# A change to a kernel

A Trainium2 kernel in raw Bass. Each change is traced through the code before it is run; then its result is given, and at the end why.

## The inputs

From the reference program:

~~~python
D_MODEL = 1024
BATCH = 1
SEQ = 512
DEPTH = 2
DEC_BATCH = 8
DEC_SEQ = 1
PAST_LEN = 2048
PAGE_SIZE = 128
N_MIXERS = 2
NSA_HEADS = 16
NSA_KV_HEADS = 4
HEAD_DIM = 64
NSA_GROUP = NSA_HEADS // NSA_KV_HEADS
NSA_Q = NSA_HEADS * HEAD_DIM
NSA_KV = NSA_KV_HEADS * HEAD_DIM
NSA_IN = NSA_Q + 6 * NSA_KV + 3 * NSA_HEADS
BLOCK = 64
TOP_BLOCKS = 16
N_LOCAL_BLOCKS = 2
WINDOW = 512
QUERY_BLOCK = 16
FORCE_SCORE = 1e4
HGRN_HEADS = 8
HGRN_DK = D_MODEL // HGRN_HEADS
HGRN_DV = D_MODEL // HGRN_HEADS
HGRN_CHUNK = 64
N_BUCKETS = 32
MAX_DISTANCE = 1024
D_FF = ((8 * D_MODEL + 3 * 256 - 1) // (3 * 256)) * 256
N_NSA = (DEPTH + 1) // 2
N_HGRN = DEPTH // 2
kernel_name = "nsa_hgrn2_hybrid_step"
_drawn_inputs = setup_inputs
def setup_inputs(seed: int = 0) -> dict:
    key = jax.random.key(seed)
    ks = jax.random.split(key, 24)
    n_pages = PAST_LEN // PAGE_SIZE
    n_used = DEC_BATCH * n_pages
    pool = n_used + (n_used + 3) // 4
    win_buf = min(WINDOW, PAST_LEN)
    nrm = jax.random.normal
    f32 = jnp.float32
    page_table = jax.random.permutation(ks[0], pool)[:n_used].reshape(DEC_BATCH, n_pages).astype(jnp.int32)
    return {
        "x_prompt": nrm(ks[1], (BATCH, SEQ, D_MODEL), f32),
        "x_sample": nrm(ks[2], (DEC_BATCH, DEC_SEQ, D_MODEL), f32),
        "cache_cmp_kv": nrm(ks[3], (N_NSA, pool, PAGE_SIZE, 2, NSA_KV_HEADS, HEAD_DIM), f32),
        "cache_slc_kv": nrm(ks[4], (N_NSA, pool, PAGE_SIZE, 2, NSA_KV_HEADS, HEAD_DIM), f32),
        "state_win_kv": nrm(ks[5], (N_NSA, DEC_BATCH, win_buf, 2, NSA_KV_HEADS, HEAD_DIM), f32),
        "state_hgrn": 0.5 * nrm(ks[6], (N_HGRN, DEC_BATCH, HGRN_HEADS, HGRN_DK, HGRN_DV), f32),
        "page_table": page_table,
        "norm_w": 1.0 + 0.05 * nrm(ks[7], (DEPTH, 4, D_MODEL), f32),
        "nsa_w_in": nrm(ks[8], (N_NSA, D_MODEL, NSA_IN), f32) * D_MODEL ** -0.5,
        "nsa_w_out": nrm(ks[9], (N_NSA, NSA_Q, D_MODEL), f32) * NSA_Q ** -0.5,
        "nsa_cmp_pe": 0.1 * nrm(ks[10], (N_NSA, 2, BLOCK, HEAD_DIM), f32),
        "nsa_cmp_w1": nrm(ks[11], (N_NSA, 2, BLOCK * HEAD_DIM, HEAD_DIM), f32) * (BLOCK * HEAD_DIM) ** -0.5,
        "nsa_cmp_w2": nrm(ks[12], (N_NSA, 2, HEAD_DIM, HEAD_DIM), f32) * HEAD_DIM ** -0.5,
        "rel_bias": 0.5 * nrm(ks[13], (N_BUCKETS, NSA_HEADS), f32),
        "hgrn_w_in": nrm(ks[14], (N_HGRN, D_MODEL, 4 * D_MODEL), f32) * D_MODEL ** -0.5,
        "hgrn_w_out": nrm(ks[15], (N_HGRN, D_MODEL, D_MODEL), f32) * D_MODEL ** -0.5,
        "hgrn_norm_w": 1.0 + 0.05 * nrm(ks[16], (N_HGRN, HGRN_DV), f32),
        "hgrn_lb_logits": nrm(ks[17], (DEPTH, HGRN_HEADS * HGRN_DK), f32),
        "ffn_w_gu": nrm(ks[18], (DEPTH, D_MODEL, 2 * D_FF), f32) * D_MODEL ** -0.5,
        "ffn_w_down": nrm(ks[19], (DEPTH, D_FF, D_MODEL), f32) * D_FF ** -0.5,
    }
def setup_inputs(seed=0):
    import zlib
    import numpy as np
    out = dict(_drawn_inputs(seed))
    spreads = {}
    factors = {}
    for name, (base, spread) in spreads.items():
        noise = np.random.default_rng([zlib.crc32(name.encode()), seed]).standard_normal(out[name].shape)
        drawn = base * np.exp(spread * noise) if base else spread * noise
        out[name] = __import__('jax').numpy.asarray(drawn.astype(out[name].dtype))
    for name, factor in factors.items():
        out[name] = (out[name] * factor).astype(out[name].dtype)
    return out
~~~

## The kernel

This version passes the check below. Parts that the changes do not touch are left out, as marked.

~~~python
import math
from contextlib import ExitStack
import numpy as np
import concourse.bass as bass
from concourse import mybir
F32 = mybir.dt.float32
F32R = mybir.dt.float32r
I32 = mybir.dt.int32
ALU = mybir.AluOpType
ACT = mybir.ActivationFunctionType
AX = mybir.AxisListType.X
P = 128
D_MODEL = 1024
KC = D_MODEL // P
SEQ = 512
NB = 8
T = SEQ + NB
TH = T // 2
# ... lines 19 to 33 left out
HH = 8
NSA_UNITS = 21
HGRN_UNITS = 32
EPS = 1e-6
# ... lines 38 to 43 left out
FINE = (0, 1, 2, 4, 8, 16)
HEAD_TILES = 3
class Seq:
    def __init__(self, eng, sem, base=0):
        self.eng, self.sem, self.base, self.n = eng, sem, base, 0
    def __call__(self, ins):
        ins.then_inc(self.sem, 1)
        self.n += 1
        return self.n
    def wait(self, n=None):
        self.eng.wait_ge(self.sem, self.base + (self.n if n is None else n))
    def link(self, ins):
        self(ins)
        self.wait()
# ... lines 58 to 60 left out
        sb = lambda n, s, d=F32: ctx.enter_context(nc.sbuf_tensor(n, s, d))
        sem = lambda n: ctx.enter_context(nc.semaphore(n))
# ... lines 63 to 66 left out
        self.ident = sb("ident", [P, P])
        self.ones = sb("ones", [P, P])
# ... lines 69 to 73 left out
        self.psum_free = [sem(f"unit_evacuated{s}") for s in range(RING)]
        self.loads = [0] * RING
        self.done = [0] * RING
        self.freed = [1] * RING
def pairs(ap):
    return ap.rearrange("p (h t) -> p h t", h=2)
# ... lines 80 to 101 left out
def linear(c, name, w, n_units, subs, kcs, src, evac, nxt, scale=None, beside=None, norm=None, early=None, late=None, work=None, unrolled=False, first=None, start=0):
    nc = c.nc
    tiles = n_units * subs
    loops, rest = tiles // RING, tiles % RING
    per = 2 if work is not None else RING // subs
    base_load, base_done, base_free = list(c.loads), list(c.done), list(c.freed)
    cut_here = not isinstance(src, tuple)
    with ExitStack() as ctx:
# ... lines 110 to 116 stand in the diff
            xh, xl = [ctx.enter_context(nc.sbuf_tensor(f"{name}_x_{n}", [P, kcs, T], F32R)) for n in ("hi", "lo")]
            x_hi, x_lo = [nc.alloc_semaphore(f"{name}_x_{n}_cut") for n in ("hi", "lo")]
        else:
            xh, xl = src
        post, ssq, y, sq = norm or (None, None, None, None)
        means = (norm is not None) + (post is not None)
        if norm is not None:
            summed, inverse, rooted, scaled, squared, added, own_done = [nc.alloc_semaphore(f"{name}_{n}") for n in
                ("token_sums", "inverse_means", "roots", "scaled", "squares", "squares_added", "chain")]
            x_new = [nc.alloc_semaphore(f"{name}_x_new{j}") for j in range(2)]
        block = ctx.enter_context(nc.Block())
        def rounds(eng, cut, first_done=None, tail=None):
# ... lines 129 to 147 left out
            for s in range(rest):
# ... lines 149 to 168 stand in the diff
        def ready(eng, j, i):
# ... lines 170 to 177 left out
        def _(sp):
# ... lines 179 to 208 left out
        def _(act):
            def cut(i, s):
                act.wait_ge(c.loaded[s], i * 16 + 16 * base_load[s])
                slot_free(act, i, s)
                act.activation(wh[:, s % 2, 0:kcs * P], c.ring[:, s, 0:kcs * P], ACT.Copy).then_inc(c.hi_cut[s], 1)
            def cut_source():
                if post is not None:
                    root(1)
                for k in range(kcs):
# ... lines 218 to 221 left out
                    if norm is not None:
                        if k >= 2:
                            act.wait_ge(added, k - 1)
                        act.activation(sq[:, k % 2, :], src[:, k, :], ACT.Square).then_inc(squared, 1)
            def root(n):
                act.wait_ge(inverse, n)
# ... lines 228 to 234 stand in the diff
                dve.wait_ge(c.loaded[s], i * 16 + 16 * base_load[s])
                slot_free(dve, i, s)
                dve.wait_ge(c.hi_cut[s], i + (base_done[s] + 1))
                dve.tensor_tensor(wl[:, s % 2, 0:kcs * P], c.ring[:, s, 0:kcs * P], wh[:, s % 2, 0:kcs * P].bitcast(F32),
                                  ALU.subtract).then_inc(c.lo_cut[s], 1)
            def cut_source():
# ... lines 241 to 265 left out
            def tail():
                if post is not None:
                    dve.wait_ge(scaled, kcs)
                dve.wait_ge(added, kcs)
                inverse_mean(ps[2])
                dve.wait_ge(rooted, means)
# ... lines 272 to 278 left out
                                             ALU.subtract).then_inc(x_lo, 1)
# ... lines 280 to 286 stand in the diff
                for k in range(1, kcs, 2):
                    pool.wait_ge(scaled, k + 1)
                    pool.tensor_tensor(src[:, k, :], src[:, k, :], y[:, 1, :], ALU.add).then_inc(x_new[1], 1)
                    pool.wait_ge(x_new[1], k // 2 + 1)
            if first is not None:
                first.gpsimd(pool)
            (rounds if work is None else rounds_beside)(pool, None)
        @block.tensor
        def _(pe):
# ... lines 296 to 326 left out
            def add_squares(k):
                pe.wait_ge(squared, k + 1)
                token_sums(ps[2], sq[:, k % 2, :], k == 0, k == kcs - 1).then_inc(added, 1)
# ... lines 330 to 335 left out
            for s in range(max(start, 1), RING):
                if s == 2 and norm is not None:
                    pe.wait_ge(inverse, means)
                one(s, 0)
# ... lines 340 to 345 stand in the diff
                        one(s, i)
# ... lines 347 to 353 left out
def evac_nsa(c, HT):
    def evac(eng, ps, j, i, ready):
        if eng is not c.nc.vector or j is None:
            return
        n = i * RING + j
        ready(eng, j, i)
        eng.tensor_tensor(pairs((c.XW[:, n, :] if n < KC else HT[:, n - KC, :])), ps[j][:, :, 0:TH], pairs(c.rstd[:, :]),
                          ALU.mult).then_inc(c.psum_free[j], 1)
# ... lines 362 to 393 left out
COLS = [slice(h * TH, (h + 1) * TH) for h in range(2)]
class Crossing:
    def __init__(self, c, name, Y, post_w, scale, xs, bank, sq, ssq, by_pool):
        sem = lambda n: c.nc.alloc_semaphore(f"{name}_{n}")
# ... lines 398 to 406 stand in the diff
        pool.wait_ge(self.squared, x + 1)
        pool.wait_ge(self.added, x + 1)
        pool.tensor_tensor(total, total, new, ALU.add).then_inc(self.added, 1)
    def sums(self, pe, h, x):
        pe.wait_ge(self.added, x + 1)
        pe.matmul(self.bank[:, h, 0:TH], self.c.ones[:, :], self.ssq[:, COLS[h]], start=True, stop=True)\
          .then_inc(self.summed, 1)
# ... lines 414 to 417 left out
    def post_mean(self, dve, own, h):
        dve.wait_ge(self.summed, h + 1)
        self.mean(dve, own, h)
    def root(self, act, n, t):
        act.wait_ge(self.inverse, n)
        act.activation(self.c.rstd[:, t], self.c.rstd[:, t], ACT.Sqrt).then_inc(self.rooted, 1)
# ... lines 424 to 437 left out
    def cut(self, act, h, k):
        t = COLS[h]
        act.wait_ge(self.x_new, h * KC + k + 1)
        act.activation(self.xs[0][:, k, t], self.c.X[:, k, t], ACT.Copy, scale=self.scale[:, k:k + 1]).then_inc(self.x_hi, 1)
# ... lines 442 to 446 left out
    def square(self, act, h, k, buffers):
        n = h * KC + k
# ... lines 449 to 454 stand in the diff
        pe.matmul(self.bank[:, h, 0:TH], self.c.ones[:, :], self.sq[:, n % buffers, :], start=k == 0, stop=k == KC - 1)\
          .then_inc(self.x_added, 1)
class Layer:
    PRE = 3
    ROUNDS = 2 * FF // RING
    DOWN = 6 * RING
    def __init__(self, c, name, w, nxt, post_w, scale, hidden, xs, ws, sq, ssq, ps, x_ready=None, out=None):
        nc = c.nc
        sem = lambda n: nc.alloc_semaphore(f"{name}_{n}")
        self.c, self.w, self.nxt, self.hidden, self.xs, self.ps, self.sq, self.x_ready, self.out_y = \
            c, w, nxt, hidden, xs, ps, sq, x_ready, out
        self.ws = ws
        self.loads, self.done, self.freed = list(c.loads), list(c.done), list(c.freed)
# ... lines 468 to 479 left out
        self.end = Crossing(c, f"{name}_end", c.XW, post_w[1], scale[1], xs, ps[3], sq, ssq,
                            [list(range(1, KC)), list(range(1, KC)) if out is None else list(range(1, KC, 2))])
# ... lines 482 to 484 left out
        self.evac = evac_swiglu(c, hidden[0], hidden[1], a_t, g_t, (self.silu, sem("hidden_made"), self.used_h))
# ... lines 486 to 489 left out
        self.base_down = 2 + self.ROUNDS
# ... lines 491 to 499 left out
        evac, ready, ps, done = self.evac, self.ready, self.ps, self.done
# ... lines 501 to 545 left out
    def scalar(self, act):
        c, ps, Y, mid, end = self.c, self.ps, self.c.XW, self.mid, self.end
        def cut(n, slot, at=None, kcs=KC):
            s = n % RING if at is None else at[1]
            if at is None:
                act.wait_ge(c.loaded[s], 16 * (self.loads[s] + 2 + n // RING))
            else:
                act.wait_ge(c.loaded[s], at[0] * 16 + 16 * (self.loads[s] + 2))
            act.activation(self.w_hi[slot][:, 0:kcs * P], c.ring[:, s, 0:kcs * P], ACT.Copy).then_inc(c.hi_cut[s], 1)
# ... lines 555 to 618 left out
        for n in range(self.DOWN + 2):
# ... lines 620 to 631 left out
                down_out(n // 2 - 1, 0)
# ... lines 633 to 644 stand in the diff
            end.root(act, 1, COLS[0])
        if self.nxt is None:
            return
# ... lines 648 to 658 stand in the diff
        own, own_end = Seq(dve, mid.chain), Seq(dve, end.chain)
        def cut(n, slot, at=None, kcs=KC):
            s = n % RING if at is None else at[1]
            if at is None:
                dve.wait_ge(c.hi_cut[s], self.done[s] + 3 + n // RING)
            else:
                dve.wait_ge(c.hi_cut[s], at[0] + (self.done[s] + 3))
            dve.tensor_tensor(self.w_lo[slot][:, 0:kcs * P], c.ring[:, s, 0:kcs * P],
                              self.w_hi[slot][:, 0:kcs * P].bitcast(F32), ALU.subtract).then_inc(c.lo_cut[s], 1)
# ... lines 668 to 705 left out
        dve.wait_ge(mid.x_added, 2 * KC)
        own.link(dve.tensor_scalar(pairs(c.rstd[:, :]), mid.bank[:, :, 0:TH], 1.0 / D_MODEL, EPS, ALU.mult, ALU.add))
        dve.reciprocal(c.rstd[:, :], c.rstd[:, :]).then_inc(mid.inverse, 1)
        dve.wait_ge(mid.rooted, 3)
# ... lines 710 to 715 stand in the diff
            if n == 0:
                self.evac(dve, self.ps, RING - 1, self.ROUNDS - 1, self.ready)
            if n == 17:
                end.post_mean(dve, own_end, 0)
            if n == 18:
                dve.wait_ge(end.rooted, 1)
                dve.wait_ge(self.down_half_out, RING)
                for j in range(RING):
                    dve.wait_ge(c.psum_free[j], self.freed[j] + self.base_down + 1)
            if 18 <= n < 22:
                for k in (2 * n - 36, 2 * n - 35):
                    end.update(dve, own_end, 0, k)
# ... lines 728 to 737 stand in the diff
        if self.nxt is None:
# ... lines 739 to 743 left out
        for k in range(KC):
            end.rest(dve, 1, k)
            if k + 3 < KC:
# ... lines 747 to 753 stand in the diff
            if half is None:
                mid.add(pool, n, pairs(ssq[:, :]), self.mq[n % 2])
# ... lines 756 to 780 left out
        for u in range(RING, 8):
            end.add(pool, u, ssq[:, COLS[0]], self.sq[:, u % 2, :])
        pool.wait_ge(self.down_half_out, RING)
# ... lines 784 to 789 stand in the diff
    def tensor(self, pe):
        c, ps, mid, end, done, freed = self.c, self.ps, self.mid, self.end, self.done, self.freed
# ... lines 792 to 808 left out
        def gate_up(bank, slot, halves=(0, 1), first=None, each=None):
            for k in range(KC):
                if first is not None:
                    pe.wait_ge(first.x_lo, halves[0] * KC + k + 1)
                mm = products(bank, slot, self.xs, k, k, halves, k == 0, k == KC - 1)
                if each is not None:
                    each(k)
            return mm
        def down(n, halves=(0, 1)):
# ... lines 818 to 820 left out
            for k in range(SUBK):
# ... lines 822 to 824 left out
                mm = products(ps[u % RING], n % 2, self.hidden, k, x, halves, sub == 0 and k == 0, sub == 1 and k == SUBK - 1)
# ... lines 826 to 833 stand in the diff
            pe.wait_ge(c.psum_free[n], freed[n])
# ... lines 835 to 884 left out
        if self.nxt is None:
# ... lines 886 to 905 stand in the diff
PAGES_A_CHUNK = 16
# ... lines 907 to 910 left out
class Attention:
    def __init__(self, c, ctx, HT, kcT, vcS, arena):
        nc = c.nc
        sb = lambda n, s: ctx.enter_context(nc.sbuf_tensor(n, s, F32))
# ... lines 915 to 924 left out
        self.gates = sb("sample_gates", [P, 3])
# ... lines 926 to 934 left out
        ps = [ctx.enter_context(nc.psum_tensor(f"row_ps{j}", [P, 512], F32)) for j in range(2)]
        made, moved = [nc.alloc_semaphore(f"row_{n}") for n in ("products", "scaled")]
        oh_in = nc.alloc_semaphore("row_onehot_loaded")
        block = ctx.enter_context(nc.Block())
        @block.sync
        def _(sp):
            sp.dma_start(oh, d["onehot_rows"][:, 0]).then_inc(oh_in, 16)
            sp.dma_start(tabs[:, :], d["tabs"]).then_inc(oh_in, 16)
            for dst, src in loaded[1]:
                sp.dma_start(dst, d[src]).then_inc(loaded[0], 16)
            for s in range(RING):
                load_tile(sp, c, d["nsa_w_in"], s, s, KC)
            sp.wait_ge(loaded[0], 16 * len(loaded[1]))
        @block.scalar
        def _(act):
            act.wait_ge(moved, 2)
            act.dma_start(d["bias_scratch"], R).then_inc(row_out, 16)
        @block.gpsimd
        def _(pool):
            pool.memset(c.ones[:, :], 1.0)
            for s in range(RING):
                pool.sem_inc(c.psum_free[s], 1)
        @block.tensor
        def _(pe):
            pe.wait_ge(oh_in, 32)
            for j in range(2):
                pe.matmul(ps[j][0:16, :], tabs[:, 0:16], oh[:, j * 512:(j + 1) * 512], start=True, stop=True)\
                  .then_inc(made, 1)
        @block.vector
        def _(dve):
            for j in range(2):
                dve.wait_ge(made, j + 1)
                dve.tensor_scalar(R[:, j * 512:(j + 1) * 512], ps[j][0:16, :], HD ** 0.5, None, ALU.mult).then_inc(moved, 1)
# ... lines 968 to 975 left out
        sem = lambda n: nc.alloc_semaphore(f"cmp_{n}")
# ... lines 977 to 995 left out
        second, moved, own_done = sem("second_products"), sem("rep_ready"), sem("chain")
        pairs_ready, cleared, kc_ready = sem("prompt_pairs_ready"), sem("keys_cleared"), sem("keys_diagonal")
        gated, gates_turned, gates_out, gate_saved, gates_in = [sem(n) for n in
            ("gates", "gates_turned", "gates_copied", "sample_gates_saved", "sample_gates_loaded")]
# ... lines 1000 to 1006 left out
        block = ctx.enter_context(nc.Block())
# ... lines 1008 to 1042 left out
        def _(pool):
            for g in range(2, NCH):
                load_chunk(pool, g, 1)
# ... lines 1046 to 1232 left out
    turns = [0, 1, 3, 6]
# ... lines 1234 to 1237 left out
def attention(c, d, at):
# ... lines 1239 to 1246 left out
        sem = lambda n: nc.alloc_semaphore(f"pa_{n}")
        sb = lambda n, s: ctx.enter_context(nc.sbuf_tensor(f"pa_{n}", s, F32))
# ... lines 1249 to 1254 left out
        qz, acc_w, O = carve(free, 0, 512), carve(free, 512, 512), carve(free, 1024, 2, 2 * P)
# ... lines 1256 to 1264 left out
        total = sb("sample_total", [P, 2])
# ... lines 1266 to 1281 left out
        block = ctx.enter_context(nc.Block())
# ... lines 1283 to 1501 left out
        def _(pool):
            pool.wait_ge(at.slot_in[slot_of(0)], loads(0))
            pool.dma_start(at.slots[slot_of(0)][P - 1:P, :, 2 * P:4 * P], at.Vnew[:, 2 * P:4 * P]).then_inc(v_patched, 16)
            for s in range(STEPS):
                pool.wait_ge(scale_ready, s + 1)
                for h in range(2):
                    for k, i, col, w in units(s, h):
                        ins = pool.tensor_scalar(E[h][s % 4][:, col:col + w], E[h][s % 4][:, col:col + w], sc[:, k:k + 1], None,
                                                 ALU.mult)
                    ins.then_inc(weighted[h], 1)
# ... lines 1512 to 1661 left out
            own.wait()
# ... lines 1663 to 1675 stand in the diff
        self.prod = two("decay_products", [P, SEQ])
        self.sig, self.A, self.kt = sb("sigmoid_q", [P, T]), sb("A", [P, SEQ]), sb("ke_tok", [P, SEQ])
# ... lines 1678 to 1682 left out
        self.state = [sb(f"state{j}", [P, NB, P]) for j in range(3)]
        self.vb = two("v_spread", [P, NB, P])
        self.fs, self.ks, self.qs = [sb(n, [P, HH, NB]) for n in ("f_sample", "k_sample", "q_sample")]
        self.lg, self.mx, self.lb, self.om = sb("logits", [P, 2, HH]), sb("max", [P, HH]), sb("lb", [P, HH]), sb("one_minus_lb", [P, HH])
        self.const_in, self.cleared, self.lb_shifted, self.lb_exp, self.chain = [sem(n) for n in
            ("constants", "cleared", "lb_shifted", "lb_exp", "chain")]
        self.f_sig, self.f_made, self.k_made, self.q_sig, self.q_made, self.q_sampled, self.q_first, self.products = [sem(n) for n in
            ("f_sigmoid", "f_made", "k_made", "q_sigmoid", "q_made", "q_sampled", "q_decayed", "decay_products")]
        self.level, self.q_up, self.k_up = sems("level"), sems("q_up"), sems("k_up")
        self.v_turned, self.v_out, self.ke_turned, self.ke_out, self.placed = [sem(n) for n in
            ("v_turned", "v_copied", "ke_turned", "ke_copied", "A_placed")]
        self.near_done, self.state_made, self.state_done, self.out_made, self.out_copied = [sem(n) for n in
            ("near_picked", "state_products", "states", "outputs", "outputs_copied")]
        self.v_saved, self.sampled, self.decayed, self.stepped, self.s_out_made, self.s_out_copied = [sem(n) for n in
            ("v_saved", "v_spread", "state_decayed", "state_stepped", "sample_outputs", "sample_outputs_copied")]
        self.v_in = [sem(f"v_spread{j}_loaded") for j in range(2)]
# ... lines 1699 to 1706 stand in the diff
        b = a.rearrange("p (n two m) -> p n two m", two=2, m=m)
# ... lines 1708 to 1715 left out
    def heads(self, n):
        tile = n - 1
        return tile // HEAD_TILES, tile % HEAD_TILES
    def evac(self, eng, ps, j, i, ready):
        c = self.c
        if eng is not c.nc.vector or j is None:
            return
        n = i * 2 + j
        ready(eng, j, i)
        if n < HEAD_TILES * HH:
            h, kind = n // HEAD_TILES, n % HEAD_TILES
            dst = (self.f, self.q, self.v)[kind][h % 2][:, :]
            if h >= 2 and kind == 0:
                eng.wait_ge(self.k_up[0], h - 1)
            if h >= 2 and kind == 2:
                eng.wait_ge(self.v_saved, 16 * (h - 1))
                eng.wait_ge(self.v_turned, h - 1)
        else:
            dst = self.gate[:, n - HEAD_TILES * HH, :]
        eng.tensor_tensor(pairs(dst), ps[j][:, :, 0:TH], pairs(c.rstd[:, :]), ALU.mult).then_inc(c.psum_free[j], 1)
# ... lines 1736 to 1771 left out
    def scalar(self, act, n):
        c = self.c
        period, phase = self.heads(n)
        hb, hc, hs = period - 1, period - 2, period - 3
# ... lines 1776 to 1778 left out
        if phase == 0:
# ... lines 1780 to 1784 left out
            if 0 <= hc < HH:
# ... lines 1786 to 1807 left out
                act.activation(self.kt[:, :], self.turns, ACT.Copy).then_inc(self.ke_out, 1)
        if phase == 1:
            if period < HH:
# ... lines 1811 to 1817 stand in the diff
                self.evacuated(act, HEAD_TILES * period + 1)
                if period:
                    act.wait_ge(self.q_made, period)
                act.activation(self.sig[:, :], self.q[period % 2][:, :], ACT.Sigmoid).then_inc(self.q_sig, 1)
# ... lines 1822 to 1827 left out
            if 0 <= hc < HH:
                act.wait_ge(self.out_made, hc + 1)
                act.activation(c.XW[:, hc, 0:SEQ], self.O, ACT.Copy).then_inc(self.out_copied, 1)
# ... lines 1831 to 1843 stand in the diff
            self.raise_keys(pool, hb, 1)
# ... lines 1845 to 1907 left out
    def vector(self, dve, n):
        period, phase = self.heads(n)
        hb, hc = period - 1, period - 2
        if n == 1:
# ... lines 1912 to 1917 stand in the diff
            if 0 <= hc < HH:
                self.pick(dve, hc, self.B1, (4, 5))
# ... lines 1920 to 1981 left out
    def near_level(self, pe, h, x, queries):
        bank, K = (self.B0, self.B1)[x // 4], self.K[h % 2]
        for i in range(TILES):
            for b in range(4):
                t = slice(i * P + 32 * b, i * P + 32 * b + 32)
                mm = pe.matmul(bank[32 * b:32 * b + 32, x % 4 * P + 32 * i:x % 4 * P + 32 * i + 32], K[:, t], queries[:, t],
                               start=True, stop=True, skip_group_check=True)
        return mm
# ... lines 1990 to 1996 stand in the diff
        is_b, is_c, is_s = [0 <= h < HH for h in (hb, hc, hs)]
        if at == 0:
# ... lines 1999 to 2011 left out
            if is_c:
                self.risen(pe, hc, 5)
                K, Q = self.K[hc % 2], self.Q[hc % 2]
# ... lines 2015 to 2042 left out
        if at == 3:
            if is_b:
                self.risen(pe, hb, 2)
# ... lines 2046 to 2062 stand in the diff
                self.near_level(pe, hb, 5, self.Q[hb % 2]).then_inc(self.level[4], 1)
            if is_c:
                pe.wait_ge(self.state_done, hc + 1)
# ... lines 2066 to 2074 left out
        if at == 5 and is_b:
            self.risen(pe, hb, 4)
            K, Q = self.K[hb % 2], self.Q[hb % 2]
            for i in range(TILES):
                for b in (0, 2):
                    s = i * P + 32 * b
# ... lines 2081 to 2140 stand in the diff
        c.pages = top.enter_context(nc.sbuf_tensor("pages", [1, NB * PAGES], I32))
        onw = top.enter_context(nc.sbuf_tensor("hgrn_norm_w", [P, 1], F32))
        loaded = top.enter_context(nc.semaphore("setup_loaded"))
        c.x_in = top.enter_context(nc.semaphore("x_reloaded"))
        c.XW = top.enter_context(nc.sbuf_tensor("mixer_out", [P, KC, T], F32))
        def layer(i, ctx, banks, w_mix, nxt, scale, x_ready=None, out=None):
            f32r = lambda n, s: ctx.enter_context(nc.sbuf_tensor(f"layer{i}_{n}", s, F32R))
            ps = [banks.enter_context(nc.psum_tensor(f"layer{i}_ps{j}", [P, 2, 512], F32)) for j in range(RING)]
            xs = [f32r(f"x_{n}", [P, KC, T]) for n in ("hi", "lo")]
            ws = [f32r(f"w_{n}", [P, 2, SUBK * P]) for n in ("hi", "lo")]
            sq = ctx.enter_context(nc.sbuf_tensor(f"layer{i}_squares", [P, 3, TH], F32))
            with ExitStack() as inner:
                hidden = [inner.enter_context(nc.sbuf_tensor(f"layer{i}_h_{n}", [P, FF, T], F32R)) for n in ("hi", "lo")]
                return Layer(c, f"layer{i}", [w_mix, d[f"w_gu{i}"], d[f"w_down{i}"]], nxt, (c.nw[:, i, 1], c.nw[:, i, 3]),
                             scale, hidden, xs, ws, sq, ssq, ps, x_ready, out)
        with ExitStack() as nsa:
            nsa.enter_context(nc.cleanup_on_exit())
            sb = lambda n, s: nsa.enter_context(nc.sbuf_tensor(n, s, F32))
            HT = sb("HT", [P, NSA_UNITS - KC, T])
# ... lines 2160 to 2186 left out
            with nc.sbuf_tensor("nsa_in_sq", [P, 2, T], F32) as sq:
# ... lines 2188 to 2193 left out
        ssq = top.enter_context(nc.sbuf_tensor("squares_summed", [P, T], F32))
        with ExitStack() as hg:
            hg.enter_context(nc.cleanup_on_exit())
            banks = hg.enter_context(ExitStack())
# ... lines 2198 to 2209 stand in the diff
            block = last.enter_context(nc.Block())
            block.sync(stage.sync)
# ... lines 2212 to 2326 left out
~~~

## The check

Each version is built for the chip and then run in the instruction-level simulator with its race detector on. The run must end, and the outputs must be finite and agree with the reference within bounds. A version can fail by a data race, a semaphore race, a deadlock, NaN or inf, wrong values, a read of memory that it has not written, or a refusal by the build. The simulator fills memory that was never written with NaN and refuses most reads of bytes that still belong to an earlier tile. The race detector takes semaphore waits and drains, with what follows from them, as order. Queue order serves between TensorE's matmuls and transposes, except in the row-tile case below; on another engine it does not order a compute instruction's write after an earlier compute instruction's read, whatever the distance. It also counts as data races, when nothing orders them, two engines on one PSUM bank and 32-partition quadrant, reads included; two matmuls from different row tiles of one tiling mode into one bank and quadrant; and two Pool instructions in which different Q7 cores both read or both write the same 16 partitions, the cores being counted from each operand's start partition. A wait on an engine's compute instruction covers its earlier compute instructions. Most reads of SBUF or PSUM bytes last written under another tensor's name are refused, padding included.

## Change 1, to the kernel above

~~~diff
--- before.py
+++ after.py
@@ -110,7 +110,7 @@
         ps = first.ps if first is not None else \
             [ctx.enter_context(nc.psum_tensor(f"{name}_ps{j}", [P, 2, 512], F32)) for j in range(per)]
         if work is not None:
-            work.use_banks([ps[2 + j // 2][:, j % 2, :] for j in range(4)])
+            work.use_banks(ps[2:4])
         wh, wl = first.ws if first is not None else \
             [ctx.enter_context(nc.sbuf_tensor(f"{name}_w_{n}", [P, 2, kcs * P], F32R)) for n in ("hi", "lo")]
         if cut_here:
@@ -149,20 +149,25 @@
                 step(loops, s)
             r, q = (loops, rest - 1) if rest else (loops - 1, RING - 1)
             evac(eng, ps, q // subs, r, ready)
-        def rounds_beside(eng, cut, first_done=None, tail=None):
+        def rounds_beside(eng, cut):
             hook = {nc.scalar: work.scalar, nc.vector: work.vector, nc.gpsimd: work.gpsimd}[eng]
             for n in range(tiles + 2):
-                if cut is not None and start <= n < tiles:
+                if n == 0:
+                    continue
+                if cut is not None and start < n < tiles:
                     cut(n // RING, n % RING)
-                if n == 0:
-                    if first_done is not None:
-                        first_done()
+                if n == 1:
+                    if eng is nc.vector:
+                        first.rooted(eng)
+                    if cut is not None:
+                        cut(0, start)
+                    work.evac(eng, ps, 0, 0, tile_used)
+                    hook(eng, n)
                     continue
-                if n == 1 and tail is not None and norm is not None:
-                    tail()
                 hook(eng, n)
                 if n <= tiles:
                     work.evac(eng, ps, (n - 1) % per, (n - 1) // per, tile_used)
+            hook(eng, tiles + 2)
         def tile_used(eng, j, i):
             n = i * per + j
             eng.wait_ge(c.tile_done[n % RING], n // RING + (base_done[n % RING] + 1))
@@ -228,7 +233,10 @@
                 act.activation(c.rstd[:, :], c.rstd[:, :], ACT.Sqrt).then_inc(rooted, 1)
             if first is not None:
                 first.scalar(act)
-            (rounds if work is None else rounds_beside)(act, cut, cut_source if cut_here else None, lambda: root(means))
+            if work is None:
+                rounds(act, cut, cut_source if cut_here else None, lambda: root(means))
+            else:
+                rounds_beside(act, cut)
         @block.vector
         def _(dve):
             def cut(i, s):
@@ -280,7 +288,10 @@
             own = Seq(dve, own_done) if norm is not None else None
             if first is not None:
                 first.vector(dve)
-            (rounds if work is None else rounds_beside)(dve, cut, cut_source if cut_here else None, tail)
+            if work is None:
+                rounds(dve, cut, cut_source if cut_here else None, tail)
+            else:
+                rounds_beside(dve, cut)
         @block.gpsimd
         def _(pool):
             if post is not None:
@@ -340,6 +351,7 @@
             if work is not None:
                 for n in range(RING, tiles):
                     one(n % RING, n // RING)
+                work.spread_out(pe)
             elif loops > 1:
                 for i in repeat(pe, 1, loops, unrolled):
                     for s in range(RING):
@@ -398,9 +410,9 @@
         self.c, self.Y, self.post_w, self.scale, self.xs = c, Y, post_w, scale, xs
         self.bank, self.sq, self.ssq, self.by_pool = bank, sq, ssq, by_pool
         self.squared, self.added, self.summed, self.inverse, self.rooted, self.y_scaled, self.x_new, self.x_hi, self.x_lo, \
-            self.x_squared, self.x_added, self.chain = [sem(n) for n in
+            self.x_squared, self.x_added, self.pre_summed, self.chain = [sem(n) for n in
             ("mixer_squares", "mixer_squares_added", "token_sums", "inverse_means", "roots", "y_scaled", "x_new", "x_hi_cut",
-             "x_lo_cut", "x_squares", "x_squares_added", "chain")]
+             "x_lo_cut", "x_squares", "x_squares_added", "next_token_sums", "chain")]
     def clear(self, pool):
         pool.memset(self.ssq[:, :], 0.0).then_inc(self.added, 1)
     def add(self, pool, x, total, new):
@@ -449,6 +461,20 @@
         if n >= buffers:
             act.wait_ge(self.x_added, n - buffers + 1)
         act.activation(self.sq[:, n % buffers, :], self.c.X[:, k, COLS[h]], ACT.Square).then_inc(self.x_squared, 1)
+    def gather(self, pool, k):
+        pool.wait_ge(self.x_squared, k + 1)
+        total = self.ssq[:, COLS[0]]
+        if k == 1:
+            pool.wait_ge(self.summed, 1)
+            pool.tensor_tensor(total, self.sq[:, 0, :], self.sq[:, 1, :], ALU.add).then_inc(self.x_added, 2)
+        else:
+            pool.wait_ge(self.x_added, k)
+            pool.tensor_tensor(total, total, self.sq[:, k % 2, :], ALU.add).then_inc(self.x_added, 1)
+    def gathered(self, pe):
+        pe.wait_ge(self.x_added, KC)
+        pe.wait_ge(self.inverse, 1)
+        pe.matmul(self.bank[:, 0, 0:TH], self.c.ones[:, :], self.ssq[:, COLS[0]], start=True, stop=True)\
+          .then_inc(self.pre_summed, 1)
     def add_squares(self, pe, h, k, buffers):
         n = h * KC + k
         pe.wait_ge(self.x_squared, n + 1)
@@ -633,12 +659,15 @@
             self.chores(act, n)
             if n in (18, 20, 22, 24):
                 down_out(n // 2 - 5, 1)
-        end.root(act, 2 if self.nxt is None else 3, COLS[1])
-        if self.nxt is not None:
-            for k in range(KC):
-                end.cut(act, 1, k)
-                end.square(act, 1, k, 2)
-            end.root(act, 4, COLS[1])
+        if self.nxt is None:
+            end.root(act, 2, COLS[1])
+            return
+        end.root(act, 2, COLS[0])
+        end.root(act, 3, COLS[1])
+        for k in range(KC):
+            end.cut(act, 1, k)
+            end.square(act, 1, k, 3)
+        end.root(act, 4, COLS[1])
     def chores(self, act, n):
         end = self.end
         if n == 17:
@@ -648,11 +677,7 @@
         if 19 <= n < 23:
             for k in (2 * n - 38, 2 * n - 37):
                 end.cut(act, 0, k)
-        if 20 <= n < 24:
-            for k in (2 * n - 40, 2 * n - 39):
                 end.square(act, 0, k, 2)
-        if n == 24:
-            end.root(act, 2, COLS[0])
     def vector(self, dve):
         c, mid, end = self.c, self.mid, self.end
         Y = c.XW
@@ -710,6 +735,8 @@
         self.rounds(dve, cut)
         base = (self.base_down - 2) * RING
         for n in range(self.DOWN + 2):
+            if n == self.DOWN + 1 and self.nxt is not None:
+                end.post_mean(dve, own_end, 1)
             if n < self.DOWN or self.nxt is not None:
                 self.down_used(dve, n - 2)
                 cut(base + n, n % 2, kcs=SUBK if n < self.DOWN else KC)
@@ -728,10 +755,11 @@
             if self.nxt is not None and 19 <= n < 23:
                 for k in (2 * n - 38, 2 * n - 37):
                     end.rest(dve, 0, k)
-            if self.nxt is not None and n == 24:
-                dve.wait_ge(end.x_added, KC)
+            if self.nxt is not None and n == self.DOWN:
+                dve.wait_ge(end.pre_summed, 1)
                 end.mean(dve, own_end, 0)
-        end.post_mean(dve, own_end, 1)
+        if self.nxt is None:
+            end.post_mean(dve, own_end, 1)
         dve.wait_ge(end.rooted, 2 if self.nxt is None else 3)
         for j in range(RING):
             dve.wait_ge(c.psum_free[j], self.freed[j] + self.base_down + 2)
@@ -747,7 +775,8 @@
                 end.update(dve, own_end, 1, k + 3)
         dve.wait_ge(end.x_added, 2 * KC)
         end.mean(dve, own_end, 1)
-        dve.wait_ge(end.rooted, 4)
+    def rooted(self, dve):
+        dve.wait_ge(self.end.rooted, 4)
     def gpsimd(self, pool):
         c, mid, end, ssq = self.c, self.mid, self.end, self.mid.ssq
         def mixed(n, half=None):
@@ -784,6 +813,9 @@
         end.pool_times(pool, 0, 1)
         for u in range(RING, 8):
             end.add(pool, u + RING, ssq[:, COLS[1]], self.sq[:, 2, :])
+            if self.nxt is not None and u < 7:
+                for k in {4: (1,), 5: (2, 3, 4, 5), 6: (6, 7)}[u]:
+                    end.gather(pool, k)
         for j in range(RING):
             pool.wait_ge(c.psum_free[j], self.freed[j] + self.base_down + 2)
         end.pool_times(pool, 1, 2 if self.nxt is None else 3)
@@ -826,8 +858,8 @@
                 if n == 4 * RING and k == 3:
                     pe.wait_ge(self.down_half_out, RING)
                     end.sums(pe, 0, 8)
-                if self.nxt is not None and 20 <= n < 24 and k in (4, 9):
-                    end.add_squares(pe, 0, 2 * (n - 20) + (k > 4), 2)
+                if self.nxt is not None and n == self.DOWN - 1 and k == 3:
+                    end.gathered(pe)
             return mm
         for n in range(RING):
             pe.wait_ge(c.lo_cut[n], done[n] + 1)
@@ -886,20 +918,21 @@
             pe.wait_ge(c.psum_free[3], freed[3] + self.base_down + 2)
             end.sums(pe, 1, 12)
             return
+        def second_sums(k):
+            if k == 5:
+                pe.wait_ge(c.psum_free[3], freed[3] + self.base_down + 2)
+                end.sums(pe, 1, 12)
         for n in range(2):
             pe.wait_ge(c.lo_cut[n], done[n] + self.base_down + self.DOWN // RING + 1)
             pe.wait_ge(end.inverse, 1)
-            gate_up(ps[n], n, (0,), first=end)
-            if n == 0:
-                pe.wait_ge(c.psum_free[3], freed[3] + self.base_down + 2)
-                end.sums(pe, 1, 12)
+            gate_up(ps[n], n, (0,), first=end, each=second_sums if n == 0 else None)
         for n in range(2):
             pe.wait_ge(c.psum_free[n], freed[n] + self.base_down + 2)
             pe.wait_ge(end.inverse, 3)
             if n == 0:
-                gate_up(ps[0], 0, (1,), first=end, each=lambda k: end.add_squares(pe, 1, k - 1, 2) if k else None)\
+                gate_up(ps[0], 0, (1,), first=end, each=lambda k: end.add_squares(pe, 1, k - 1, 3) if k else None)\
                     .then_inc(c.tile_done[0], 1)
-                end.add_squares(pe, 1, KC - 1, 2)
+                end.add_squares(pe, 1, KC - 1, 3)
             else:
                 gate_up(ps[n], n, (1,), first=end).then_inc(c.tile_done[n], 1)
         pe.wait_ge(end.inverse, 4)
@@ -1663,13 +1696,13 @@
     for s in range(RING):
         c.loads[s] += 1
 class Recurrence:
-    def __init__(self, c, ctx, d, gate):
+    def __init__(self, c, ctx, d, gate, onw):
         nc = c.nc
         sb = lambda n, s, t=F32: ctx.enter_context(nc.sbuf_tensor(f"rec_{n}", s, t))
         sem = lambda n: nc.alloc_semaphore(f"rec_{n}")
         sems = lambda n: [sem(f"{n}{j}") for j in range(7)]
         two = lambda n, s: [sb(f"{n}{j}", s) for j in range(2)]
-        self.c, self.d, self.gate = c, d, gate
+        self.c, self.d, self.gate, self.onw = c, d, gate, onw
         self.base_free = list(c.freed)
         self.f, self.q, self.v = [two(n, [P, T]) for n in ("f", "q", "v")]
         self.K, self.Q, self.vt = [two(n, [P, SEQ]) for n in ("K", "Q", "v_tok")]
@@ -1699,8 +1732,14 @@
         self.state_in = [sem(f"state{j}_loaded") for j in range(3)]
         self.state_saved = [sem(f"state{j}_saved") for j in range(3)]
         self.final_saved = sem("final_states_saved")
-    def use_banks(self, banks):
-        self.B0, self.B1, self.turns, self.O = banks
+        self.head_of, self.head_to, self.rms = sb("norm_head_of", [P, HH, HH]), sb("norm_head_to", [HH, HH, P]), sb("norm_inverse_rms", [HH, T])
+        self.norm_consts, self.squared, self.squares_in, self.inverse, self.rooted, self.gate_made, self.gated, self.spread_in, \
+            self.normed = [sem(f"norm_{n}") for n in ("constants", "squares", "squares_added", "inverse_means", "roots",
+                                                      "gates", "gated", "spread", "done")]
+        self.sq = [self.sig, self.f[0], self.q[0], self.v[0], self.f[1], self.q[1], self.v[1], self.sig]
+    def use_banks(self, pairs_of_banks):
+        self.near_banks, self.out_banks = pairs_of_banks
+        self.B0, self.B1, self.turns, self.O = [b[:, j, :] for b in pairs_of_banks for j in range(2)]
     def evacuated(self, eng, n):
         eng.wait_ge(self.c.psum_free[n % 2], self.base_free[n % 2] + n // 2 + 1)
     def halves(self, a, m):
@@ -1811,7 +1850,7 @@
                 self.evacuated(act, HEAD_TILES * period)
                 act.activation(self.f[period % 2][:, :], self.f[period % 2][:, :], ACT.Sigmoid).then_inc(self.f_sig, 1)
         if phase == 2:
-            if 0 <= hs < HH:
+            if 0 <= hs < HH - 1:
                 act.wait_ge(self.s_out_made, hs + 1)
                 act.activation(c.XW[:, hs, SEQ:T], self.turns[:, 0:NB], ACT.Copy).then_inc(self.s_out_copied, 1)
             if period < HH:
@@ -1831,13 +1870,73 @@
         g = n - 2 - HEAD_TILES * HH
         if 0 <= g < HH:
             self.evacuated(act, HEAD_TILES * HH + g)
-            act.activation(self.gate[:, g, :], self.gate[:, g, :], ACT.Sigmoid)
+            act.activation(self.gate[:, g, :], self.gate[:, g, :], ACT.Sigmoid).then_inc(self.gate_made, 1)
+        if n == 27:
+            act.wait_ge(self.level[0], HH)
+            act.wait_ge(self.k_up[0], HH)
+            act.wait_ge(self.q_up[0], HH)
+            act.wait_ge(self.v_turned, HH)
+            act.wait_ge(self.v_saved, 16 * (HH - 1))
+            self.squares(act, range(0, 3))
+        if n == 28:
+            self.squares(act, range(3, 6))
+        if n == 30:
+            act.wait_ge(self.v_saved, 16 * HH)
+            self.squares(act, (6,))
+        if n == 31:
+            act.wait_ge(self.s_out_made, HH)
+            act.activation(c.XW[:, HH - 1, SEQ:T], self.turns[:, 0:NB], ACT.Copy).then_inc(self.s_out_copied, 1)
+            act.wait_ge(self.squares_in, 1)
+            self.squares(act, (7,))
+        if n == 32:
+            act.wait_ge(self.inverse, 1)
+            act.activation(self.rms[:, :], self.rms[:, :], ACT.Sqrt).then_inc(self.rooted, 1)
+    def squares(self, act, heads):
+        for h in heads:
+            act.wait_ge(self.out_copied, h + 1)
+            act.wait_ge(self.s_out_copied, h + 1)
+            act.activation(self.sq[h][:, :], self.c.XW[:, h, :], ACT.Square).then_inc(self.squared, 1)
+    def sum_squares(self, pe, heads):
+        for h in heads:
+            pe.wait_ge(self.squared, h + 1)
+            for x in range(2):
+                mm = pe.matmul(self.near_banks[0:HH, x, 0:TH], self.head_of[:, h, :], self.sq[h][:, COLS[x]], start=h == 0,
+                               stop=h == HH - 1, skip_group_check=True)
+            mm.then_inc(self.squares_in, 1)
+    def spread_out(self, pe):
+        pe.wait_ge(self.rooted, 1)
+        for h in range(HH):
+            if h >= 2:
+                pe.wait_ge(self.normed, h - 1)
+            for x in range(2):
+                mm = pe.matmul((self.out_banks, self.near_banks)[h % 2][:, x, 0:TH], self.head_to[:, h, :], self.rms[:, COLS[x]],
+                               start=True, stop=True)
+            mm.then_inc(self.spread_in, 1)
+    def gate_heads(self, dve, heads):
+        for h in heads:
+            y = self.c.XW[:, h, :]
+            dve.wait_ge(self.squared, h + 1)
+            dve.wait_ge(self.gate_made, h + 1)
+            dve.scalar_tensor_tensor(y, y, self.onw[:, 0:1], self.gate[:, h, :], ALU.mult, ALU.mult).then_inc(self.gated, 1)
+    def norm_heads(self, dve, heads):
+        for h in heads:
+            y = self.c.XW[:, h, :]
+            dve.wait_ge(self.gated, h + 1)
+            dve.wait_ge(self.spread_in, h + 1)
+            dve.tensor_tensor(pairs(y), pairs(y), (self.out_banks, self.near_banks)[h % 2][:, :, 0:TH], ALU.mult)\
+               .then_inc(self.normed, 1)
     def gpsimd(self, pool, n):
         period, phase = self.heads(n)
         hb, hc = period - 1, period - 2
         if n == 1:
             pool.memset(self.A[:, :], 0.0).then_inc(self.cleared, 1)
             pool.memset(self.near[:, :, :], 0.0).then_inc(self.cleared, 1)
+        if n == 4:
+            pool.memset(self.head_of[:, :, :], 0.0).then_inc(self.norm_consts, 1)
+            pool.tensor_copy(self.head_to[:, :, :], self.c.ident[0:HH, 0:HH].unsqueeze(2).broadcast_to([HH, HH, P]))\
+                .then_inc(self.norm_consts, 1)
+            pool.wait_ge(self.norm_consts, 2)
+            pool.memset(self.head_of[:, :, :].rearrange("p a b -> p (a b)")[:, 0:HH * HH:HH + 1], 1.0).then_inc(self.norm_consts, 1)
         if phase == 0:
             self.raise_keys(pool, hb, 0)
             self.raise_keys(pool, hc, 6)
@@ -1912,6 +2011,17 @@
             self.own = Seq(dve, self.chain)
             self.lower_bound(dve, self.own)
         own = self.own
+        if n == 32:
+            r = self.rms[:, :]
+            dve.wait_ge(self.squares_in, HH)
+            own.link(dve.tensor_scalar(pairs(r), self.near_banks[0:HH, :, 0:TH], 1.0 / P, EPS, ALU.mult, ALU.add))
+            dve.reciprocal(r, r).then_inc(self.inverse, 1)
+        if 28 <= n <= 33:
+            self.gate_heads(dve, range(0, 2) if n == 28 else (n - 27,))
+        if n == 34:
+            self.norm_heads(dve, range(HH - 1))
+            self.gate_heads(dve, (HH - 1,))
+            self.norm_heads(dve, (HH - 1,))
         if phase == 0:
             self.raise_queries(dve, hb, 0)
             self.raise_queries(dve, hc, 6)
@@ -1990,7 +2100,22 @@
     def risen(self, pe, h, j):
         pe.wait_ge(self.q_up[j], h + 1)
         pe.wait_ge(self.k_up[j], h + 1)
+    def sample_out(self, pe, h):
+        pe.wait_ge(self.stepped, h + 1)
+        pe.wait_ge(self.q_sampled, h + 1)
+        for b in range(NB):
+            mm = pe.matmul(self.turns[:, b:b + 1], self.state[h % 3][:, b, :], self.qs[:, h, b:b + 1], start=True, stop=True)
+        mm.then_inc(self.s_out_made, 1)
     def tensor(self, pe, point):
+        if point == 57:
+            pe.wait_ge(self.norm_consts, 3)
+            pe.wait_ge(self.near_done, HH * len(FINE))
+            pe.wait_ge(self.placed, HH)
+        if point == 60:
+            pe.wait_ge(self.s_out_copied, HH - 1)
+            self.sample_out(pe, HH - 1)
+        if point in (57, 59, 61):
+            self.sum_squares(pe, {57: range(0, 3), 59: range(3, 6), 61: range(6, HH)}[point])
         tile, second = point // 2, point % 2
         period, at = tile // HEAD_TILES, 2 * (tile % HEAD_TILES) + second
         hb, hc, hs = period - 1, period - 2, period - 3
@@ -2046,17 +2171,9 @@
                 if hb:
                     pe.wait_ge(self.placed, hb)
                 self.near_level(pe, hb, 4, self.Q[hb % 2]).then_inc(self.level[3], 1)
-            if is_s:
-                pe.wait_ge(self.stepped, hs + 1)
-                pe.wait_ge(self.q_sampled, hs + 1)
-                if is_c:
-                    pe.wait_ge(self.state_done, hc + 1)
-                else:
-                    pe.wait_ge(self.s_out_copied, hs)
-                for b in range(NB):
-                    mm = pe.matmul(self.turns[:, b:b + 1], self.state[hs % 3][:, b, :], self.qs[:, hs, b:b + 1],
-                                   start=True, stop=True)
-                mm.then_inc(self.s_out_made, 1)
+            if is_s and is_c:
+                pe.wait_ge(self.state_done, hc + 1)
+                self.sample_out(pe, hs)
         if at == 4:
             if is_b:
                 self.risen(pe, hb, 3)
@@ -2081,60 +2198,6 @@
                     mm = pe.matmul(self.B1[32 * b:32 * b + 32, 256 + 32 * i:288 + 32 * i], K[:, s:s + 32],
                                    Q[:, s + 32:s + 64], start=True, stop=True, skip_group_check=True)
             mm.then_inc(self.level[5], 1)
-def hgrn_norm(c, gate, sq, onw):
-    nc = c.nc
-    with ExitStack() as ctx:
-        sem = lambda n: nc.alloc_semaphore(f"hn_{n}")
-        sb = lambda n, s: ctx.enter_context(nc.sbuf_tensor(f"hn_{n}", s, F32))
-        pick = sb("pick", [P, HH, HH])
-        spread = sb("spread", [HH, HH, P])
-        r = sb("inverse_rms", [HH, T])
-        ps = ctx.enter_context(nc.psum_tensor("hn_ps", [HH, 2, 512], F32))
-        ps_b = [ctx.enter_context(nc.psum_tensor(f"hn_spread{j}", [P, 2, 512], F32)) for j in range(2)]
-        squared, summed, mean_in, rooted, own_done, spread_in, gated, normed, consts = [sem(n) for n in
-            ("squares", "sums", "means", "roots", "chain", "spread_in", "gated", "normed", "consts")]
-        block = ctx.enter_context(nc.Block())
-        @block.tensor
-        def _(pe):
-            pe.wait_ge(consts, 3)
-            for h in range(HH):
-                pe.wait_ge(squared, h + 1)
-                for x in range(2):
-                    mm = pe.matmul(ps[:, x, 0:TH], pick[:, h, :], sq[:, h, x * TH:(x + 1) * TH], start=h == 0,
-                                   stop=h == HH - 1, skip_group_check=True)
-            mm.then_inc(summed, 1)
-            pe.wait_ge(rooted, 1)
-            for h in range(HH):
-                if h >= 2:
-                    pe.wait_ge(normed, h - 1)
-                for x in range(2):
-                    mm = pe.matmul(ps_b[h % 2][:, x, 0:TH], spread[:, h, :], r[:, x * TH:(x + 1) * TH], start=True, stop=True)
-                mm.then_inc(spread_in, 1)
-        @block.scalar
-        def _(act):
-            for h in range(HH):
-                act.activation(sq[:, h, :], c.XW[:, h, :], ACT.Square).then_inc(squared, 1)
-            act.wait_ge(mean_in, 1)
-            act.activation(r[:, :], r[:, :], ACT.Sqrt).then_inc(rooted, 1)
-        @block.vector
-        def _(dve):
-            own = Seq(dve, own_done)
-            dve.memset(pick[:, :, :], 0.0).then_inc(consts, 1)
-            dve.tensor_copy(spread[:, :, :], c.ident[0:HH, 0:HH].unsqueeze(2).broadcast_to([HH, HH, P])).then_inc(consts, 1)
-            dve.wait_ge(consts, 2)
-            dve.memset(pick[:, :, :].rearrange("p a b -> p (a b)")[:, 0:HH * HH:HH + 1], 1.0).then_inc(consts, 1)
-            for h in range(HH):
-                dve.wait_ge(squared, h + 1)
-                dve.scalar_tensor_tensor(c.XW[:, h, :], c.XW[:, h, :], onw[:, 0:1], gate[:, h, :], ALU.mult, ALU.mult)\
-                   .then_inc(gated, 1)
-            dve.wait_ge(summed, 1)
-            own.link(dve.tensor_scalar(pairs(r[:, :]), ps[:, :, 0:TH], 1.0 / P, EPS, ALU.mult, ALU.add))
-            dve.reciprocal(r[:, :], r[:, :]).then_inc(mean_in, 1)
-            for h in range(HH):
-                dve.wait_ge(gated, h + 1)
-                dve.wait_ge(spread_in, h + 1)
-                dve.tensor_tensor(pairs(c.XW[:, h, :]), pairs(c.XW[:, h, :]), ps_b[h % 2][:, :, 0:TH], ALU.mult)\
-                   .then_inc(normed, 1)
 def program(nc, d):
     with ExitStack() as top:
         c = Core(nc, top)
@@ -2198,12 +2261,10 @@
             stage = layer(0, hg, banks, d["nsa_w_out"], d["hgrn_w_in"], (c.nw[:, 0, 2], c.nw[:, 1, 0]), x_ready=c.x_in)
             gate = hg.enter_context(nc.sbuf_tensor("hgrn_gate", [P, HH, T], F32))
             with ExitStack() as shared:
-                rec = Recurrence(c, shared, d, gate)
+                rec = Recurrence(c, shared, d, gate, onw)
                 linear(c, "hgrn_in", d["hgrn_w_in"], HGRN_UNITS, 1, KC, tuple(stage.xs), rec.evac, (d["hgrn_w_out"], KC),
                        early=rec.constants, work=rec, first=stage, start=2)
             banks.close()
-            with nc.sbuf_tensor("hgrn_squares", [P, HH, T], F32) as squares:
-                hgrn_norm(c, gate, squares, onw)
         with ExitStack() as last:
             last.enter_context(nc.cleanup_on_exit())
             stage = layer(1, last, last, d["hgrn_w_out"], None, (c.nw[:, 1, 2], None), out=d["y"])
~~~

### Trace

1. Hunks in order.
- `use_banks(ps[2:4])`: the same four PSUM banks, handed over as two pairs.
- `rounds_beside`: n = 0 is skipped. At n = 1 come `first.rooted` (vector), `cut(0, start)`, evac of tile 0, then the hook. One extra hook runs at tiles + 2 = 34.
- scalar and vector calls: split on `work`. PE: `work.spread_out(pe)` after the last tile.
- `Crossing`: new semaphore `pre_summed`, new `gather` (Pool into `ssq[:, COLS[0]]`) and `gathered` (PE into `bank[:, 0]`).
- `Layer.scalar`: roots 2, 3 and 4 after the loop, half 1 squares over 3 buffers, half 0 squares beside the cuts.
- `Layer.vector`: `mean(0)` at n = 24, `post_mean(1)` at the top of n = 25, the wait for root 4 moved to `rooted`.
- `Layer.gpsimd`: gathers between adds. `Layer.tensor`: `gathered` at n = 23, sums of half 1 at k = 5 of the first `gate_up`.
- `Recurrence`: `head_of`, `head_to`, `rms`, nine semaphores, `sq` aliases of f, q, v and sig, and the norm split over n = 27..34. `sample_out(7)` moves to point 60. `hgrn_norm` is removed.

2. Does the gather chain on `x_added` deadlock? Pool runs add(8), gather 1; add(9), gathers 2..5; add(10), gathers 6, 7; add(11). add(8) needs `squared` 9, from the scalar `down_out(4, 1)` at n = 18. Scalar squares k = 0, 1 at n = 19. Gather 1 takes both and adds 2. At n = 20, squares 2 and 3 need `x_added` 1 and 2: there. `down_out(5, 1)` ends n = 20, gives `squared` 10 and releases add(9). At n = 21, squares 4 and 5 need 3 and 4, from gathers 2 and 3. At n = 22, squares 6 and 7 need 5 and 6, from gathers 4 and 5. Then `down_out(6, 1)` releases add(10) and gathers 6, 7. PE at n = 23 finds 8. The chain runs without a cycle.

3. Are the bytes ordered? Gather 1 overwrites `ssq[:, COLS[0]]` after `wait_ge(self.summed, 1)`, so PE has read it. Each later gather waits for `x_added` k, its own previous result. `gathered` writes ps[3] half 0 after `inverse` 1, hence after the vector read. The open down group is in ps[3] half 1, another 2 KiB bank. `mean(0)` overwrites rstd half 0 after `pre_summed`, which follows every x update of half 0, the Pool ones included. `then_inc(self.x_added, 2)` is an increment of two on a compute instruction. The Trainium skill's overview says compute semaphores go by 1, without saying whether a larger step is refused; some doubt stays.

4. Does `x_added` have two racing writers? Pool brings it to 8. PE's half 1 increments come after PE waited for 8 in `gathered`, so the order is fixed. Half 1 squares start with x = 8, slot 2, whose last reader is Pool's add(11). Scalar passed root(3), behind `inverse` 3, `summed` 2 and `added` 13. x = 9 in slot 0 needs 7 (gather 6), x = 10 in slot 1 needs 8 (gather 7), x = 11 needs 9 (PE's first). PE uses the same modulus 3.

5. Does `post_mean(1)` before the cut of tile 25 block? PE reaches `second_sums(5)` with tile 24's cut only, and `x_lo` 1..6 from n = 19..21. It waits for `psum_free[3]`, from scalar n = 24, and `added` 13, from Pool after scalar n = 24. Nothing there needs tile 25. The `inverse` order stays post 0, pre 0, post 1, pre 1, and the scalar roots follow it 1 to 4.

6. n = 1 of `rounds_beside`, start = 2. Scalar cuts tile 2 after `slot_free`, that is after tile 0. The loop then cuts 3..31, so no tile is cut twice or missed. Vector waits for root 4 before `work.evac` reads rstd. `own` is made in the hook at n = 1, and evac does not use it.

7. Norm constants: Pool at n = 4 clears `head_of`, copies `head_to`, waits for 2, sets the diagonal (0:64:9, 8 elements), count 3. PE waits for 3 at point 57. All operands are SBUF from partition 0. `head_to` adds 4096 bytes, `head_of` 256, `rms` 2080; the SBUF total cannot be formed from the printed lines.

8. Scalar n = 27 squares heads 0..2 into sig, f[0], q[0], after `level[0]`, `k_up[0]`, `q_up[0]` and `v_turned` of 8 and `v_saved` 112. n = 28 fills v[0], f[1], q[1]; v[1] waits for `v_saved` 128 at n = 30; sig again waits for `squares_in` 1. Could another reader of f[1] or q[1] be later? The printed evac frees f by `k_up[0]` and v by `v_saved` and `v_turned`, matching these waits. The full list of q readers is in left out lines and is not guessed at.

9. PE point 57 writes B0 and B1, quadrant 0, after `near_done` 48 and `placed` 8. The last picks of head 7 come at vector n = 28 after `gate_heads(0, 1)`, which needs only scalar n = 27. That needs s_out of head 5 (point 51), `out_made` 7 (point 52) and earlier work. No cycle. Each x has its own bank, and `start=h == 0` opens each. Level writes of head 7 to B1 at points 51 to 54 precede it.

10. Point 60: `sample_out(7)` writes turns. `state_done` 8 was waited for at point 58 (`is_c`), `s_out_copied` 7 comes at scalar n = 30. Who gives `stepped` 8? `vector` and `gpsimd` compute only hb and hc, so head 7's step on either falls by n = 30, before the vector wait on `squares_in` 8 at n = 32. Scalar n = 31 copies the sample, squares head 7, and PE point 61 finishes. Its cut of tile 31 needs tile 29 only.

11. Tail. Vector n = 32 reads near banks after `squares_in` 8, `own.link`, reciprocal. Scalar n = 32 makes gate 6 before waiting for `inverse`, so vector n = 33 gets `gate_made` 7. n = 33 gives 8. PE spreads after `rooted`, which follows scalar's copies out of turns and O. Spread h = 7 needs `normed` 6; vector norms 0..6 with `spread_in` up to 7, then gates and norms head 7. `gate_heads` waits for `squared` h + 1 before overwriting XW, and `norm_heads` for `gated` h + 1. The product, x·onw·gate·rms, is unchanged. The last layer keeps roots 1 and 2 and its `post_mean(1)` after the loop.

12. Weighing: no printed line yields a race, cycle or wrong factor. The riskiest new access is the square written into f, q, v and sig, closed by the five waits at n = 27 and the two later ones. Remaining doubt lies in unseen q readers, the increment of 2 and SBUF space. The forecast is a pass.

Verdict before the run: it passes the check (chance of passing: 72 in 100).

### Result

The version passed the check. It also gave the right result on a Trainium2 chip.

## Why change 1 passed

A near version deadlocked:

~~~text
DeadlockException: Deadlock detected!
simulate(): machine quiescent with 33 timeline(s) still parked — deadlock:
  core 0 I-10283: parked on SemWait { wait: SyncWait { sync_type: semaphore, id: 111, ant_name: Some("rest_cut3"), wait_mode: sem_ge_imm, wait_value: Some(24), wait_reg: None }, receive_overhead_ns: 0 }
  core 0 I-10778: parked on SemWait { wait: SyncWait { sync_type: semaphore, id: 155, ant_name: Some("layer0_end_x_squares_added"), wait_mode: sem_ge_imm, wait_value: Some(5), wait_reg: None }, receive_overhead_ns: 8 }
[cut]
~~~

From that version to this one:

~~~diff
--- before.py
+++ after.py
@@ -815,5 +815,5 @@
             end.add(pool, u + RING, ssq[:, COLS[1]], self.sq[:, 2, :])
             if self.nxt is not None and u < 7:
-                for k in {4: (1,), 5: (2, 3), 6: (4, 5, 6, 7)}[u]:
+                for k in {4: (1,), 5: (2, 3, 4, 5), 6: (6, 7)}[u]:
                     end.gather(pool, k)
         for j in range(RING):
~~~

The place most easily broken is the cycle between scalar and Pool in the half-0 squares. `square` with two buffers waits for `self.x_added, n - buffers + 1`, so square 6 needs 5 and square 7 needs 6. Gather 1 adds two and each later gather adds one, so gather 4 gives 5 and gather 5 gives 6. In the scalar loop `self.chores(act, n)` stands before `down_out(n // 2 - 5, 1)`. At n = 22 scalar therefore makes squares 6 and 7 before `down_out(6, 1)`, whose square Pool's `end.add` at u = 6 awaits.

The line `{4: (1,), 5: (2, 3, 4, 5), 6: (6, 7)}` puts gathers 4 and 5 before that add. They need only squares 4 and 5, made at n = 21, and `down_out(5, 1)` of n = 20.

The near version held `5: (2, 3), 6: (4, 5, 6, 7)`. Gather 4 stood behind the add at u = 6, that add behind `down_out(6, 1)`, and this behind square 6, which waited for gather 4. The message shows it: `layer0_end_x_squares_added` parked at `wait_value: Some(5)`. The wait on `rest_cut3` is likely only a consequence.

The deciding rule comes from the code: each engine issues in program order, and a wait must not depend on an increment placed behind it through another engine.

The trace in hindsight. The forecast was right. Step 2 decided it: it walked the interleaving of adds, gathers and squares and put square 6's need of 5 on gather 4, exactly the value at which the near version parked. The result settles step 3's doubt about `then_inc(self.x_added, 2)` and step 7's SBUF total: both build and pass. Step 8's unseen q readers raised no race in the detector. Step 10 took `stepped` from the heads that `vector` and `gpsimd` compute, with the stepping lines left out, and step 6 read `slot_free`, whose body is not printed, as a wait for tile 0; both rested on left-out lines.

To carry over. When work is interleaved into another engine's in-order stream through a small ring of buffers, check for each buffer wait that the instruction freeing it does not stand behind one that needs what the waiting engine issues later.
